# A change to a kernel

A Trainium2 kernel in raw Bass. Each change is traced through the code before it is run; then its result is given, and at the end why.

## The inputs

From the reference program:

~~~python
D_MODEL = 1024
BATCH = 1
SEQ = 256
DEPTH = 2
HEAD_DIM = 64
ROPE_THETA = 500000.0
ROT_DIM = HEAD_DIM // 4
GRID_W = 64
EPS = 1e-6
NEG_INF = -1e30
QBLK = 128
A_HEADS = 3 * D_MODEL // (4 * HEAD_DIM)
A_WIDTH = A_HEADS * HEAD_DIM
A_PATTERNS = ((128, 1), (512, 4), (2048, 16))
B_GROUP_DIM = 64
B_GROUPS = D_MODEL // (4 * B_GROUP_DIM)
B_WIDTH = B_GROUPS * B_GROUP_DIM
B_CHUNK = 128
EVEN_IN = 3 * A_WIDTH + 2 * B_WIDTH
C_HEADS = D_MODEL // (2 * HEAD_DIM)
C_Q_RANK = D_MODEL // 4
C_KV_RANK = D_MODEL // 8
C_NOPE = HEAD_DIM
C_ROPE = HEAD_DIM // 2
C_V = HEAD_DIM
D_HEADS = D_MODEL // (2 * HEAD_DIM)
D_KV_HEADS = 2
D_GROUP = D_HEADS // D_KV_HEADS
D_THETA = 10000.0
ODD_IN = C_Q_RANK + C_KV_RANK + C_ROPE + (D_HEADS + 2 * D_KV_HEADS) * HEAD_DIM
N_EXPERTS = 16
EC_FACTOR = 2
EXPERT_FF = 512
N_Q_HEADS = 8
N_KV_HEADS = 2
GROUP = N_Q_HEADS // N_KV_HEADS
WINDOW = 128
ATTN_BLOCK = WINDOW
Q_WIDTH = N_Q_HEADS * HEAD_DIM
KV_WIDTH = N_KV_HEADS * HEAD_DIM
def setup_inputs(seed=0):
    out = dict(first_inputs(seed))
    for name, value in second_inputs(seed + 1).items():
        if name != "x":
            out[name + "_2"] = value
    return out
def setup_inputs(seed=0):
    import zlib
    import numpy as np
    out = dict(_drawn_inputs(seed))
    spreads = {}
    factors = {'even_gmlp_norm': 2.966,
     'even_b_spatial': 2.881,
     'odd_cq_norm': 8.0,
     'odd_ckv_norm': 8.0,
     'odd_dq_norm': 8.0,
     'odd_dk_norm': 8.0,
     'norm_ffn1_2': 4.677,
     'norm_mix_2': 3.495,
     'norm_ffn2_2': 5.541,
     'attn_sinks_2': 18.126,
     'conv_ln_g_2': 22.343,
     'conv_ln_b_2': 23.126,
     'gate_a_b_2': 51.319,
     'gate_x_b_2': 33.801,
     'norm_final_2': 22.141,
     'conv_b_b_2': 8.0,
     'lru_conv_b_2': 4.944,
     'rel_bias_2': 3.226}
    for name, (base, spread) in spreads.items():
        noise = np.random.default_rng([zlib.crc32(name.encode()), seed]).standard_normal(out[name].shape)
        drawn = base * np.exp(spread * noise) if base else spread * noise
        out[name] = jnp.asarray(drawn.astype(out[name].dtype))
    for name, factor in factors.items():
        out[name] = (out[name] * factor).astype(out[name].dtype)
    return out
~~~

## The kernel

This version passes the check below. Parts that the changes do not touch are left out, as marked.

~~~python
from contextlib import ExitStack
import concourse.bass as bass
import numpy as np
from concourse import mybir
F32 = mybir.dt.float32
F32R = mybir.dt.float32r
ACT = mybir.ActivationFunctionType
ALU = mybir.AluOpType
AX = mybir.AxisListType
P = 128
T = 256
NT = T // P
D = 1024
KD = D // P
SLOT = 4096
# ... lines 16 to 21 left out
FT = FF // P
UNITS = 3 * FT
UNIT = SLOT // 4
NEAR = 64
SPLIT = 4
HD = 64
A_HEADS, C_HEADS, G_HEADS, S_HEADS = 12, 8, 8, 8
# ... lines 29 to 47 left out
    at, out = 0, {}
# ... lines 49 to 55 left out
def build(nc, stream, ahead, params, consts, buckets, final_rows, x_in, out):
    ctx = ExitStack()
    with ctx:
# ... lines 59 to 75 left out
        stat = sb("stat", [P, 256])
        kept_base = nc.sbuf_base
        kept_slot = sb("kept_slot", [P, SLOT])
        bank = [ctx.enter_context(nc.psum_tensor(f"bank{i}", [P, 512], F32)) for i in range(8)]
# ... lines 80 to 87 left out
        def region(at, shape):
            n = int(np.prod(shape))
            ap = W[:, at:at + n]
            if len(shape) == 2:
                return ap.rearrange("p (a b) -> p a b", a=shape[0])
            if len(shape) == 3:
                return ap.rearrange("p (a b c) -> p a b c", a=shape[0], b=shape[1])
            return ap
        def part(name, base, at, shape, past=0):
            return nc.alloc_sbuf_tensor_at(name, [P] + shape, F32R, offset=base + 4 * at + past)
        hT_hi = part("hT_hi", hT_base, 0, [KD, T])
        norm_lo, cat_lo = part("norm_lo", cat_base, 0, [KD, T]), part("cat_lo", xn_base, 0, [KD, T])
        near_both = nc.alloc_sbuf_tensor_at("near_both", [P, 2, KD, T], F32R, offset=hT_base - NEAR)
        near_lo, near_hi = near_both[:, 0, :, :], near_both[:, 1, :, :]
        act_hi, act_lo = (part(name, work_base, at, [2, T], NEAR) for name, at in (("act_hi", 3072), ("act_lo", 3584)))
        unit_hi, unit_lo = part("unit_hi", work_base, 5632, [SPLIT, UNIT]), part("unit_lo", work_base, 9728, [SPLIT, UNIT])
        rec_units = [[part(f"rec_unit{b}_{i}", base, at + i * UNIT, [UNIT]) for i in range(2)]
# ... lines 105 to 111 stand in the diff
        x_loaded = [sem("x0_loaded"), sem("x1_loaded")]
        first_in = [sem(f"first{u}_in") for u in range(3)]
# ... lines 114 to 130 left out
        turn_src = sem("turn_src")
# ... lines 132 to 139 left out
        squared = sem("squared")
        heads_out = sem("heads_out")
# ... lines 142 to 167 left out
        unit_used = sem("unit_used")
# ... lines 169 to 257 left out
        A_GROUPS = pair_groups([(lambda t, b=b: uA[:, t, A_QK + b * P:A_QK + (b + 1) * P], P, qkA[b]) for b in range(12)])
        uC = region(0, (NT, 1280))
# ... lines 260 to 266 stand in the diff
        row_scale = xnf[:, 0:T]
        cT = xnf[:, 0:768].rearrange("p (k t) -> p k t", k=3)
# ... lines 269 to 273 left out
        C1_GROUPS = [
            ([(uC[:, t, k * P:(k + 1) * P], k * T + t * P, P, P) for k in range(2) for t in range(NT)],
             [(cT[:, k, :], (P, k * T, T), cg[:, k:k + 1]) for k in range(2)]),
            ([(uC[:, t, 256:384], t * P, P, P) for t in range(NT)], [(cT[:, 2, :], (P, 0, T), cg[:, 2:3])]),
# ... lines 278 to 335 left out
        TURNS, TURN_AT = [], {}
# ... lines 337 to 344 left out
        TURN_DONE, totals = [], {}
        for name, (first, end) in TURN_AT.items():
# ... lines 347 to 350 left out
        def turn_pe(pe, name, lo=0, hi=None):
            first, end = TURN_AT[name]
            for g in range(first + lo, end if hi is None else first + hi):
                if g >= 4:
                    pe.wait_ge(*TURN_DONE[g - 4])
                for src, at, rows, cols in TURNS[g][0]:
                    out = bank[g % 4][0:rows, at:at + cols]
                    if name == "s1" and g == end - 1:
                        last = nc.tensor.matmul(out, src, flip, start=True, stop=True)
                    else:
                        last = nc.tensor.transpose(out, src, ident)
                last.then_inc(turned, 1)
        def turn_evac(eng, which, name, lo=0, hi=None):
            first, end = TURN_AT[name]
            for g in range(first + lo, end if hi is None else first + hi):
                if g % 2 != which:
                    continue
                eng.wait_ge(turned, g + 1)
                for dst, (rows, at, n), gain in TURNS[g][1]:
                    src = bank[g % 4][0:rows, at:at + n]
                    if which == 0:
                        last = nc.scalar.activation(dst, src, ACT.Copy, scale=1.0 if gain is None else gain)
                    elif gain is None:
                        last = nc.vector.tensor_copy(dst, src)
                    else:
                        last = nc.vector.tensor_scalar(dst, src, gain, None, ALU.mult)
                last.then_inc(turn_out[which], 1)
# ... lines 378 to 384 left out
        def split_evac(eng, which, name, j):
            g = TURN_AT[name][0] + j - CAT_FROM.get(name, 0)
            if which == 0:
                eng.wait_ge(turned, g + 1)
            else:
                eng.wait_ge(turn_hi, TURN_DONE[g][1])
            left_lo = cat_lo if name.startswith("cat") else norm_lo
            for kk in range(2):
                k = 2 * j + kk
                src = split_bank(name, g)[:, kk * T:(kk + 1) * T]
                if name in NEAR_TURNS:
                    high, low = near(near_hi, k), near(near_lo, k)
                else:
                    high, low = hT_hi[:, k, :], left_lo[:, k, :]
                gain = None if name.startswith("cat") else gains[:, int(name[1:]), k:k + 1]
                if which == 0:
                    last = nc.scalar.activation(high, src, ACT.Copy, scale=1.0 if gain is None else gain)
                elif gain is None:
                    last = nc.vector.tensor_tensor(low, src, high.bitcast(F32), ALU.subtract)
                else:
                    last = nc.vector.scalar_tensor_tensor(low, src, gain, high.bitcast(F32), ALU.mult,
                                                          ALU.subtract)
            last.then_inc(turn_lo if which else turn_hi, 1)
        def turns_out(eng, name):
            first, end = TURN_AT[name]
            for g in range(max(first, end - 2), end):
                eng.wait_ge(*TURN_DONE[g])
# ... lines 412 to 414 left out
            return max(3 * f, 1)
        def down_unit(f):
# ... lines 417 to 423 stand in the diff
        def low_count(name, u):
            return sum(1 for i in range(u + 1) if not slot_end(name, i))
        FOLLOWS_UNITS = ("ffn1", "ffn2")
        UNIT_BASE, LOW_BASE = {}, {}
        for name in STAGE_UNITS:
            UNIT_BASE[name] = sum(STAGE_UNITS[i] for i in UNIT_BASE)
            LOW_BASE[name] = sum(low_count(i, STAGE_UNITS[i] - 1) for i in LOW_BASE)
        def raw_unit(name, u):
# ... lines 432 to 439 stand in the diff
            return unit_hi[:, buffer(name, u), :]
        def low_buf(name, u):
            if name in ("r_in", "r_out"):
                return rec_units[(u + (16 if name == "r_out" else 0)) % 3][1][:, :]
            return unit_lo[:, buffer(name, u), :]
        def split_high(act, name, u, it=0):
            n = START[name] + u // 4
            if name == "a_in" and u < 3:
                act.wait_ge(first_in[u], 16)
            elif u % 4 == 0 or (name == "a_in" and u == 3):
                act.wait_ge(slot_in[n % RING], 16 * (n // RING + 1) + 16 * it)
            if u >= depth(name) or name in FOLLOWS_UNITS or name == "r_out":
                act.wait_ge(unit_used, UNIT_BASE[name] + u - depth(name) + 1 + PASS_UNITS * it)
            nc.scalar.activation(high_buf(name, u), raw_unit(name, u), ACT.Copy).then_inc(hi_done, 1)
        def split_low(v, name, u, it=0):
            n = START[name] + u // 4
            v.wait_ge(hi_done, UNIT_BASE[name] + u + 1 + PASS_UNITS * it)
            low = nc.vector.tensor_tensor(low_buf(name, u), raw_unit(name, u), high_buf(name, u).bitcast(F32),
                                          ALU.subtract)
            low.then_inc(slot_used[n % RING] if slot_end(name, u) else lo_done, 1)
        def high_ready(pe, name, u, it=0):
            pe.wait_ge(hi_done, UNIT_BASE[name] + u + 1 + PASS_UNITS * it)
        def low_ready(pe, name, u, it=0):
            n = START[name] + u // 4
            if slot_end(name, u):
                pe.wait_ge(slot_used[n % RING], n // RING + 1 + it)
            else:
                pe.wait_ge(lo_done, LOW_BASE[name] + low_count(name, u) + (PASS_UNITS - RING) * it)
# ... lines 468 to 470 left out
        def left_ready(pe, name, j):
# ... lines 472 to 476 left out
            else:
                pe.wait_ge(*TURN_DONE[TURN_AT[turns][0] + j - TURNED_FROM.get(turns, 0)])
        def plain(n, width, last=True):
# ... lines 480 to 508 left out
        def proj_bank(m, t):
            return bank[(4 if split_stage(m) else 0) + 2 * t + m % 2]
        def freed(m, t):
            return sum(1 for i in range(m + 1) if i not in UNCOUNTED and not (i in LAST_ADDS and (t == 1 or split_stage(i)[0] in TAILS)))
        def proj_pe(pe, name):
            for m in range(*PROJ_AT[name]):
                n, tiles, rhs, lhs, width, last_use = PROJ[m]
                loaded(pe, n)
                for t in range(NT):
                    if m >= 2 and m not in (PROJ_AT["c_up"][0], PROJ_AT["c_up"][0] + 1):
                        ge(pe, proj_free[t], freed(m - 2, t))
                    for k in range(tiles):
                        mm = nc.tensor.matmul(proj_bank(m, t)[:, 0:width], lhs(k, t), rhs(k),
                                              start=(k == 0), stop=(k == tiles - 1))
                    if t == 1 and last_use:
# ... lines 524 to 531 stand in the diff
                width = PROJ[m][4]
                for t in range(NT):
                    if m >= 2:
                        ge(pe, proj_free[t], freed(m - 2, t))
                if m in LAST_ADDS and name in TAILS and name != "r_out":
                    for t in range(NT):
                        for j in range(4):
                            u = 4 * (m - first) + j
                            high = high_buf(name, u).rearrange("p (k c) -> p k c", k=2)
                            low = low_buf(name, u).rearrange("p (k c) -> p k c", k=2)
                            high_ready(pe, name, u)
                            low_ready(pe, name, u)
                            for kk in range(2):
                                for left, right in ((left_hi, high), (left_lo, high), (left_hi, low)):
                                    mm = nc.tensor.matmul(proj_bank(m, t)[:, 0:width],
# ... lines 547 to 549 left out
                                                          skip_group_check=True)
                            if t == 1:
                                mm.then_inc(unit_used, 1)
# ... lines 553 to 557 left out
                for j in range(4):
                    u = 4 * (m - first) + j
                    high = high_buf(name, u).rearrange("p (k c) -> p k c", k=2)
                    low = low_buf(name, u).rearrange("p (k c) -> p k c", k=2)
# ... lines 562 to 564 left out
                    if name == "r_out" and u == 7:
                        low_ready(pe, name, u)
                        for t in range(NT):
# ... lines 568 to 572 left out
                            mm.then_inc(unit_used if t else tail_done, 1)
# ... lines 574 to 581 left out
                    for kk in range(2):
                        for t in range(NT):
                            mm = nc.tensor.matmul(proj_bank(m, t)[:, 0:width], left_hi[:, 2 * j + kk, t * P:(t + 1) * P],
                                                  low[:, kk, 0:width], start=False, stop=(j == 3 and kk == 1),
                                                  skip_group_check=True)
                    mm.then_inc(unit_used, 1)
                    if after is not None:
                        after(m - first, j)
        def split_proj(eng, which, name, dst=None, midway=None, after=None, among=None, evac=None, factor=None):
            first, end = PROJ_AT[name]
            part_of = split_low if which else split_high
            for j in range(4):
                if j == 2 and midway is not None:
                    midway()
                if j >= TURNED_FROM.get(SPLIT_PROJ[name], 0):
                    if evac is not None:
                        evac(eng, j)
                    elif name not in ("a_out", "s_out"):
                        split_evac(eng, which, SPLIT_PROJ[name], j)
                if j >= EARLY or name not in STAGE_AFTER.values():
                    part_of(eng, name, j)
            if factor is not None:
# ... lines 604 to 610 stand in the diff
                if dst is not None and dst(m - first) is not None:
                    proj_copy_one(eng, m, which, dst(m - first))
                if after is not None:
                    after(m - first)
# ... lines 615 to 621 stand in the diff
                eng.wait_ge(proj_done[t], sum(1 for i in range(m + 1)
                                              if not (t == 1 and PROJ[i][5]) and split_stage(i) is None))
        ROW_SCALED = {"a_in": "n0", "c_in": "n2"}
        def proj_copy_one(eng, m, t, dst, scalar=None):
            proj_out(eng, m, t)
            src = proj_bank(m, t)[:, 0:PROJ[m][4]]
# ... lines 628 to 630 left out
            row = ROW_SCALED.get(name)
# ... lines 632 to 648 left out
        def residual_add(v, name, rows_done=None):
# ... lines 650 to 786 left out
        def route_rows_pe(pe, p, q, t):
            pe.wait_ge(*(X_SOURCE[p] if t else PARTS[p][2]))
            for j in (2, 3):
                g = TURN_AT[f"n{q}"][0] + j
                pe.wait_ge(*TURN_DONE[g - 2 if t else g - 4])
# ... lines 792 to 940 left out
        def restore_pool(pool):
            pool.wait_ge(power_out, POWERS["f0"] + 1)
            pool.wait_ge(turned, TURN_AT["n4"][1])
# ... lines 944 to 950 left out
        def norm_pe(pe, q):
# ... lines 952 to 955 left out
            for g in range(first, end):
                if g >= 4:
                    pe.wait_ge(*TURN_DONE[g - 4])
# ... lines 959 to 1004 left out
        def turn_probs_pe(pe, name, i):
            g = PAIR_AT[name] + i
            pe.wait_ge(norm_done, g + 1)
            for hh in range(2):
                ge(pe, probsT_done, 2 * g - 1 + hh)
                for s in range(NT):
                    for t in range(NT):
                        mm = nc.tensor.transpose(bank[hh][:, s * T + t * P:s * T + (t + 1) * P],
                                                 PROBS[name][:, g % 3, hh, t * T + s * P:t * T + (s + 1) * P], ident)
                mm.then_inc(probs_turned, 1)
        def weigh_pe(pe, name, i):
            g, heads = PAIR_AT[name] + i, HEADS[name][2 * i:2 * i + 2]
            ge(pe, cat_low, g - 1)
            for s in range(NT):
                for hh in range(2):
                    if s == 0:
                        pe.wait_ge(probsT_done, 2 * g + hh + 1)
                    at = hh * NT * T + s * T
                    mm = nc.tensor.matmul(bank[2 + g % 2][64 * hh:64 * hh + 64, 0:T], heads[hh][2](s),
# ... lines 1024 to 1036 stand in the diff
                if i == 1 and name == "a":
                    pe.wait_ge(*TURN_DONE[TURN_AT["cat_a"][0]])
                if i >= 1:
                    weigh_pe(pe, name, i - 1)
            if before_last is not None:
                before_last()
            weigh_pe(pe, name, n - 1)
# ... lines 1044 to 1062 left out
                nc.scalar.activation(PROBS_T[name][:, g % 2, hh * 512:(hh + 1) * 512], bank[hh][:, :],
                                     ACT.Copy).then_inc(probsT_done, 1)
        def heads_hi_act(act, name, i):
# ... lines 1066 to 1075 stand in the diff
                    probsT_act(act, name, i - 1)
                if i >= 2:
                    heads_hi_act(act, name, i - 2)
            probsT_act(act, name, n - 1)
            heads_hi_act(act, name, n - 2)
            heads_hi_act(act, name, n - 1)
# ... lines 1082 to 1105 left out
        def norm_probs_dve(v, name, i):
# ... lines 1107 to 1112 left out
            for hh in range(2):
                for t in range(NT):
                    row, c = PROBS[name][:, g % 3, hh, t * T:(t + 1) * T], 2 * hh + t
                    last = nc.vector.tensor_scalar(row, row, rsum[:, c:c + 1], None, ALU.mult)
            last.then_inc(norm_done, 1)
        def heads_lo_dve(v, name, i):
            g = PAIR_AT[name] + i
# ... lines 1120 to 1126 stand in the diff
            if first is not None:
# ... lines 1128 to 1135 stand in the diff
                    heads_lo_dve(v, name, i - 2)
                if between is not None:
                    between(i)
            if last is not None:
                last(v)
            heads_lo_dve(v, name, n - 2)
            heads_lo_dve(v, name, n - 1)
        def rope(v, items, half, signal=None, at=TMP, scratch=W):
# ... lines 1144 to 1169 left out
        def a_mix_dve(v):
# ... lines 1171 to 1194 left out
            def gate_product():
                v.wait_ge(gating_done, 1)
                for g in range(4):
                    mixed = bank[0][:, g * P:(g + 1) * P].rearrange("p (t c) -> p t c", t=NT)
                    gu = gate_u[:, :, g * HD:(g + 1) * HD]
                    last = nc.vector.scalar_tensor_tensor(gu, mixed, pc("bs")[:, g:g + 1], gu, ALU.add, ALU.mult)
                last.then_inc(turn_src, 1)
            def after(c):
                if c == 1:
                    gate_norm()
                elif c == 2:
                    gate_scale()
                elif c == 3:
                    rotate()
                    gate_product()
# ... lines 1210 to 1216 stand in the diff
            nc.vector.memset(band[:, 2 * P:3 * P], 0.0)
            step(v, nc.vector.tensor_tensor(band[:, P:2 * P], band[:, P:2 * P], ident, ALU.subtract))
            step(v, nc.vector.tensor_scalar(band[:, P:2 * P], band[:, P:2 * P], TIE, -TIE, ALU.mult, ALU.add))
            split_proj(v, 1, "a_out")
            residual_add(v, "a_out", lambda: turn_evac(v, 1, "n1", 0, 2))
        def a_mix_act(act):
            def after(c):
# ... lines 1224 to 1227 left out
                elif c == 4:
# ... lines 1229 to 1232 left out
        def a_mix_pe(pe):
            def after(c, j):
# ... lines 1235 to 1244 left out
                elif c == 4:
                    pe.wait_ge(turn_src, 2)
                    turn_pe(pe, "a")
            split_proj_pe(pe, "a_in", after)
            projected(pe, "a_in")
            turns_out(pe, "a")
            def gated_turn():
                turn_pe(pe, "cat_a")
            attend_pe(pe, "a", gated_turn)
            split_proj_pe(pe, "a_out", rows_done=lambda: route_turn_pe(pe, 1, 1))
# ... lines 1255 to 1260 stand in the diff
            def latents():
                v.wait_ge(proj_free[0], freed(C_IN, 0))
                v.wait_ge(proj_free[1], freed(C_IN, 1))
                for t in range(NT):
                    for i, cols in enumerate((slice(0, 256), slice(256, 384))):
                        last = nc.vector.tensor_tensor_reduce(xnf[:, 768 + 384 * t + cols.start:768 + 384 * t + cols.stop], uC[:, t, cols],
                                                              uC[:, t, cols], 1.0, 0.0, ALU.mult, ALU.add,
                                                              stat[:, 80 + 2 * i + t:81 + 2 * i + t])
                step(v, last)
                nc.vector.tensor_scalar(stat[:, 80:82], stat[:, 80:82], 1.0 / 256, EPS, ALU.mult, ALU.add)
                nc.vector.tensor_scalar(stat[:, 82:84], stat[:, 82:84], 1.0 / 128, EPS, ALU.mult,
                                        ALU.add).then_inc(power_in, 1)
                for t in range(NT):
                    rope(v, [(uC[:, t, 384:416].unsqueeze(1), ropeC[:, 0, t, :], ropeC[:, 1, t, :])], 16, at=1536 + 64 * t, scratch=xnf)
                for t in range(NT):
                    nc.vector.tensor_copy(kc[:, t, :, HD:C_DIM],
                                          uC[:, t, 384:416].unsqueeze(1).to_broadcast([P, C_HEADS, C_DIM - HD]))
                v.wait_ge(power_out, POWERS["latents"] + 1)
                for t in range(NT):
                    nc.vector.tensor_scalar(uC[:, t, 0:256], uC[:, t, 0:256], stat[:, 104 + t:105 + t], None, ALU.mult)
                    last = nc.vector.tensor_scalar(uC[:, t, 256:384], uC[:, t, 256:384], stat[:, 106 + t:107 + t], None,
                                                   ALU.mult)
                last.then_inc(turn_src, 1)
# ... lines 1284 to 1290 stand in the diff
            def head_rope(t, lo, hi):
                rope(v, [(uC[:, t, lo:hi].rearrange("p (h c) -> p h c", c=HD), ropeD[:, 0, t, :], ropeD[:, 1, t, :])],
                     16, at=768, scratch=xnf)
            def queries():
                for t in range(NT):
                    gained(t, 1)
                v.wait_ge(squared, 2)
                step(v, nc.vector.tensor_reduce(stat[:, 84:100], sq_q.rearrange("p t (h c) -> p (t h) c", c=HD), AX.X,
                                                ALU.add))
                nc.vector.tensor_scalar(stat[:, 84:100], stat[:, 84:100], 1.0 / HD, EPS, ALU.mult,
                                        ALU.add).then_inc(power_in, 1)
                v.wait_ge(heads_out, NT)
                head_rope(0, 512, 1024)
                v.wait_ge(proj_free[0], freed(C_IN + 3 + 1, 0))
                v.wait_ge(proj_free[1], freed(C_IN + 3 + 1, 1))
# ... lines 1306 to 1325 stand in the diff
                v.wait_ge(power_out, POWERS["heads_k"] + 1)
                for t in range(NT):
                    for b in range(4):
                        at = 1024 + (b // 2) * HD
                        last = nc.vector.tensor_scalar(dkk[:, t, b, :], uC[:, t, at:at + HD],
# ... lines 1331 to 1339 stand in the diff
                    split_evac(eng, 1, "n2", j)
# ... lines 1341 to 1354 stand in the diff
                    if c == 2:
                        last = nc.scalar.activation(uC[:, t, 1152:1280], src[:, P:2 * P], ACT.Copy, scale=rs)
                    last.then_inc(squared, 1)
            def after(c):
                if c == 1:
                    squares(1)
                    for m in range(*PROJ_AT["c_up"]):
                        if m == PROJ_AT["c_up"][1] - 1:
# ... lines 1363 to 1379 stand in the diff
                if c == 1 and j == 2:
                    pe.wait_ge(turn_src, 3)
                    turn_pe(pe, "c1")
# ... lines 1383 to 1399 stand in the diff
        def moe_slots(n0, e, first):
            back = sum(1 for at in HELD if not first or at < (e, 0))
# ... lines 1402 to 1409 left out
        route_bank = [[bank[4 + 2 * t + PROJ_AT[name][0] % 2] for t in range(NT)] for name in ("a_out", "c_out")]
        rank_bank = [[bank[5 + 2 * t - PROJ_AT[name][0] % 2] for t in range(NT)] for name in ("a_out", "c_out")]
# ... lines 1412 to 1417 left out
        def moe_pe(pe, l, n0):
# ... lines 1419 to 1425 left out
            for k in range(4):
                if k % 2 == 0:
                    pe.wait_ge(*TURN_DONE[turns + k // 2])
# ... lines 1429 to 1431 left out
            for t in range(NT):
                for k in range(4, KD):
                    if t:
                        pe.wait_ge(*TURN_DONE[turns + k // 2])
# ... lines 1436 to 1463 left out
            def group(g, first, final=False):
                seen = 4 * l + g
                later = 0 if first else 32 * (g - 1)
                for e in range(GRP):
# ... lines 1468 to 1480 left out
                    for half, n in enumerate((na, nb)):
# ... lines 1482 to 1484 left out
                        for kk in range(4):
                            for j in range(4):
                                mm = nc.tensor.matmul(bank[4 + e % 2][32 * j:32 * j + 32, 0:256],
# ... lines 1488 to 1490 left out
                                                      skip_group_check=True)
# ... lines 1492 to 1512 left out
                    for j in range(4):
# ... lines 1514 to 1517 left out
                        for i in range(4):
                            mm = nc.tensor.matmul(bank[7][32 * i:32 * i + 32, 0:256],
                                                  actT_e[:, e % 2, j * CAP:(j + 1) * CAP],
                                                  w[:, j, i * 256:(i + 1) * 256], start=(j == 0), stop=(j == 3),
                                                  skip_group_check=True)
# ... lines 1523 to 1536 left out
                for i in range(4):
                    half, t = divmod(i, 2)
                    mm = nc.tensor.matmul(bank[2 * t + half][:, :], pcur[:, t * P:(t + 1) * P],
                                          ybuf[:, half * 512:(half + 1) * 512], start=first, stop=True,
                                          skip_group_check=True)
# ... lines 1542 to 1709 left out
        def ffn_pe(pe, i):
# ... lines 1711 to 1714 left out
            def hidden(f, u, which, it):
                out = hidden_bank(f, which)[:, 0:T]
                high, low = parts(u)
# ... lines 1718 to 1724 left out
                mm.then_inc(unit_used, 1)
            def first_hidden():
                units = [(hidden_bank(0, which)[:, 0:T], *parts(u)) for which, u in enumerate((gate_unit(0), up_unit(0)))]
                def by_high(j):
                    pe.wait_ge(turn_hi, TURN_DONE[first + j][1])
# ... lines 1730 to 1733 left out
                def by_low(j):
                    pe.wait_ge(*TURN_DONE[first + j])
                    for k in (2 * j, 2 * j + 1):
                        for out, high, low in units:
                            mm = nc.tensor.matmul(out, high[:, k, :], near(near_lo, k), start=False, stop=(k == KD - 1))
                            if k == KD - 1:
                                mm.then_inc(unit_used, 1)
# ... lines 1741 to 1771 left out
            def down(f, it=0):
                u = down_unit(f)
                high, low = high_buf(name, u), low_buf(name, u)
                high_ready(pe, name, u, it)
                pe.wait_ge(ffn_act, base + f + 1 + PASS * it)
                if f == FT - 1:
                    low_ready(pe, name, u, it)
                    for i, (t, cols) in enumerate(FFN_ORDER[name]):
# ... lines 1780 to 1785 left out
                        mm.then_inc(unit_used if i == 3 else tail_done, 1)
# ... lines 1787 to 1801 left out
                mm.then_inc(unit_used, 1)
# ... lines 1803 to 1840 left out
        def ffn_dve(v, i):
            base, name = FT * i, f"ffn{i}"
            def scaled(f, which, it=0):
                u, out = (up_unit(f), up_f) if which else (gate_unit(f), silu_f)
                v.wait_ge(unit_used, UNIT_BASE[name] + u + 1 + PASS_UNITS * it)
                nc.vector.tensor_tensor(out[:, f % 2, :], hidden_bank(f, which)[:, 0:T], row_scale,
                                        ALU.mult).then_inc(ffn_scaled, 1)
            def product(f, it=0):
                if f >= 2:
                    v.wait_ge(unit_used, UNIT_BASE[name] + down_unit(f - 2) + 1 + PASS_UNITS * it)
# ... lines 1851 to 1884 left out
            for i, (t, cols) in enumerate(FFN_ORDER[name]):
                if i == 3:
                    v.wait_ge(unit_used, UNIT_BASE[name] + UNITS)
# ... lines 1888 to 1897 left out
        def s_mix_pe(pe):
            n0 = START["s_in"]
            places = [(n0, 0, P), (n0, 2 * P, 3 * P), (n0 + 1, 0, P), (n0 + 1, 2 * P, 3 * P)]
            for c, (n, av, ag) in enumerate(places):
# ... lines 1902 to 1904 left out
                for at, col in ((0, av), (T, ag)):
                    for k in range(KD):
                        if c == 0 and at == 0 and k % 2 == 0:
                            pe.wait_ge(*TURN_DONE[TURN_AT["n5"][0] + k // 2])
# ... lines 1909 to 1921 left out
            pe.wait_ge(wide_dve, 4)
            projected(pe, "s_in")
# ... lines 1924 to 1930 stand in the diff
            attend_pe(pe, "s")
            pe.wait_ge(conv_done, 1)
# ... lines 1933 to 1936 left out
            first, end = PROJ_AT["s_out"]
            for u, (c, j) in enumerate(MIXED_UNITS):
                high = high_buf("s_out", u).rearrange("p (k c) -> p k c", k=2)
                low = low_buf("s_out", u).rearrange("p (k c) -> p k c", k=2)
# ... lines 1941 to 1949 left out
                if (c, j) == MIXED_UNITS[-1]:
                    low_ready(pe, "s_out", u)
                    for t in range(NT):
                        for kk in range(2):
                            for left, right in ((hT_hi, high), (cat_lo, high), (hT_hi, low)):
                                mm = nc.tensor.matmul(proj_bank(first + c, t)[:, :], left[:, 2 * j + kk, t * P:(t + 1) * P],
                                                      right[:, kk, :], start=False, stop=(kk == 1 and right is low),
                                                      skip_group_check=True)
                        mm.then_inc(unit_used if t else tail_done, 1)
# ... lines 1959 to 1962 left out
                for kk in range(2):
                    for t in range(NT):
                        for left in (hT_hi, cat_lo):
                            nc.tensor.matmul(proj_bank(first + c, t)[:, :], left[:, 2 * j + kk, t * P:(t + 1) * P],
                                             high[:, kk, :], start=(j == 0 and kk == 0 and left is hT_hi), stop=False,
                                             skip_group_check=True)
# ... lines 1969 to 1973 left out
                mm.then_inc(unit_used, 1)
# ... lines 1975 to 2020 left out
        def s_mix_dve(v):
# ... lines 2022 to 2062 left out
            last.then_inc(turn_src, 1)
            turn_evac(v, 1, "s1")
            v.wait_ge(rows_in, 32)
            between = [107, 114, 120, 126, 128]
# ... lines 2067 to 2092 left out
        def conv_low(v, j):
            g = TURN_AT["cat_s"][0] + j - 2
            v.wait_ge(turn_hi, TURN_DONE[g][1])
            nc.vector.tensor_tensor(cat_lo[:, 2 * j:2 * j + 2, :], silu_s[:, 2 * j - 4:2 * j - 2, :],
                                    hT_hi[:, 2 * j:2 * j + 2, :].bitcast(F32), ALU.subtract).then_inc(turn_lo, 1)
# ... lines 2098 to 2100 left out
        def r_mix_pe(pe):
            turns = TURN_AT["n8"][0]
            def halves(g):
                for i in range(2):
                    u, out = 2 * g + i, bank[(g + 4) % 8][:, i * T:(i + 1) * T]
                    high = high_buf("r_in", u).rearrange("p (k c) -> p k c", k=KD)
                    low = low_buf("r_in", u).rearrange("p (k c) -> p k c", k=KD)
                    high_ready(pe, "r_in", u)
                    for k in range(KD):
                        if u == 0 and k % 2 == 0:
                            pe.wait_ge(*TURN_DONE[turns + k // 2])
# ... lines 2112 to 2116 left out
                    mm.then_inc(unit_used, 1)
# ... lines 2118 to 2142 left out
        def r_mix_act(act):
# ... lines 2144 to 2152 left out
            for g in range(4):
                act.wait_ge(unit_used, UNIT_BASE["r_in"] + 2 * g + 2)
# ... lines 2155 to 2159 left out
        def r_gelu_act(act, g):
            act.wait_ge(unit_used, UNIT_BASE["r_in"] + 2 * g + 10)
# ... lines 2162 to 2507 left out
def weight_stream(i):
    s = np.zeros((N_SLOTS, P, SLOT), np.float32)
    ahead = np.zeros((2 * AHEAD, P, SLOT), np.float32)
    def put(n, pieces):
        w, at = s[n].reshape(P, KD, 512), 0
        for m in pieces:
            w[:, :, at:at + m.shape[1]] = m.reshape(KD, P, -1).transpose(1, 0, 2)
            at += m.shape[1]
# ... lines 2516 to 2518 left out
    def experts(name, l):
        for e in range(E):
# ... lines 2521 to 2530 left out
            three[2].reshape(P, 4, D)[:] = i["moe_w_down"][l, e].reshape(4, P, D).transpose(1, 0, 2)
    def ffn(name, g, u, d):
        cut = lambda m, f: m[:, f * P:(f + 1) * P].reshape(KD, P, P).transpose(1, 0, 2).reshape(P, UNIT)
# ... lines 2534 to 2537 left out
        for n, m in enumerate(units):
            s[START[name] + n // 4][:, (n % 4) * UNIT:(n % 4 + 1) * UNIT] = m
    wide("a_in", np.roll(i["even_w_in"][0], 512, 1))
    wide("a_out", i["even_w_out"][0])
    experts("moe0", 0)
# ... lines 2543 to 2549 stand in the diff
    wide("c_out", i["odd_w_out"][0])
    experts("moe1", 1)
    ffn("ffn0", i["ffn1_wg_2"][0], i["ffn1_wu_2"][0], i["ffn1_wd_2"][0])
    w, n = i["even_w_in_2"][0], START["s_in"]
    a, g = (lambda c: w[:, 768 + c * P:896 + c * P]), (lambda c: w[:, 1280 + c * P:1408 + c * P])
    put(n, [a(0), g(0), a(1), g(1)])
    put(n + 1, [a(2), g(2), a(3), g(3)])
    put(n + 2, [w[:, 0:512]])
    put(n + 3, [w[:, 512:768]])
    w = i["even_w_out_2"][0].reshape(4, 2, P, 2, 512).transpose(3, 0, 2, 1, 4)
# ... lines 2560 to 2590 left out
~~~

## The check

Each version is built for the chip and then run in the instruction-level simulator with its race detector on. The run must end, and the outputs must be finite and agree with the reference within bounds. A version can fail by a data race, a semaphore race, a deadlock, NaN or inf, wrong values, a read of memory that it has not written, or a refusal by the build. The simulator fills memory that was never written with NaN and refuses most reads of bytes that still belong to an earlier tile. The race detector takes semaphore waits and drains, with what follows from them, as order. Queue order serves between TensorE's matmuls and transposes, except in the row-tile case below; on another engine it does not order a compute instruction's write after an earlier compute instruction's read, whatever the distance. It also counts as data races, when nothing orders them, two engines on one PSUM bank and 32-partition quadrant, reads included; two matmuls from different row tiles of one tiling mode into one bank and quadrant; and two Pool instructions in which different Q7 cores both read or both write the same 16 partitions, the cores being counted from each operand's start partition. A wait on an engine's compute instruction covers its earlier compute instructions. Most reads of SBUF or PSUM bytes last written under another tensor's name are refused, padding included.

## Change 1, to the kernel above

~~~diff
--- before.py
+++ after.py
@@ -105,7 +105,7 @@
                      for b, (base, at) in enumerate(((kept_base, 0), (kept_base, 2 * UNIT), (work_base, 12352)))]
         rec_left = part("rec_left", work_base, 2048, [KD, T])
         TMP = 14848 - 3072
-        PROBS = {"a": region(8704, (3, 2, NT * T)), "c": region(9728, (3, 2, NT * T)), "s": region(TMP, (3, 2, NT * T))}
+        PROBS = {"a": region(8704, (3, 2, NT * T)), "c": region(2560, (3, 2, NT * T)), "s": region(TMP, (3, 2, NT * T))}
         PROBS_T = {"a": region(11776, (2, 2 * NT * T)), "s": region(9728, (2, 2 * NT * T)), "c": cat}
         const_in = sem("const_in")
         params_in = sem("params_in")
@@ -260,7 +260,7 @@
         upq = region(2560, (NT, 768))
         kc = region(4096, (NT, C_HEADS, C_DIM))
         vC = region(13824, (NT, 512))
-        qcT = region(5632, (C_HEADS, T))
+        qcT = region(11776, (C_HEADS, T))
         kcT = region(7680, (C_HEADS, T))
         dT = [uC[:, b % 2, 512 + b // 2 * T:512 + (b // 2 + 1) * T] if b < 4 else uC[:, b % 2, 0:T] for b in range(6)]
         xnf = xn[:, :, :].rearrange("p a b -> p (a b)")
@@ -417,7 +417,7 @@
             return min(3 * f + 4, UNITS - 1)
         PASS = 8
         PASS_UNITS = 3 * PASS
-        STAGE_UNITS = {"a_in": 24, "a_out": 8, "c_in": 12, "c_out": 8, "ffn0": UNITS, "s_out": 8, "ffn1": UNITS,
+        STAGE_UNITS = {"a_in": 24, "a_out": 8, "c_in": 10, "c_out": 8, "ffn0": UNITS, "s_out": 8, "ffn1": UNITS,
                        "ffn2": UNITS, "r_in": 16, "r_out": 8, "ffn3": UNITS}
         def slot_end(name, u):
             return u % 4 == 3 or u == STAGE_UNITS[name] - 1
@@ -432,8 +432,9 @@
             return slot(START[name] + u // 4)[:, (u % 4) * UNIT:(u % 4 + 1) * UNIT]
         def depth(name):
             return 3 if name in ("r_in", "r_out") else SPLIT
+        FIRST_BUF = {"s_out": 2, "ffn1": 2}
         def buffer(name, u):
-            return (u if name == "ffn3" else UNIT_BASE[name] + u) % SPLIT
+            return (FIRST_BUF.get(name, 0) + u) % SPLIT
         def high_buf(name, u):
             if name in ("r_in", "r_out"):
                 return rec_units[(u + (16 if name == "r_out" else 0)) % 3][0][:, :]
@@ -524,8 +525,10 @@
                         release(mm, n)
                     else:
                         mm.then_inc(proj_done[t], 1)
-        def split_proj_pe(pe, name, after=None, rows_done=None):
+        def split_proj_pe(pe, name, after=None, rows_done=None, chunks=None):
             first, end = PROJ_AT[name]
+            if chunks is not None:
+                end = first + chunks
             left_lo = norm_lo if name in ("a_in", "c_in") else cat_lo
             left_hi = rec_left if name == "r_out" else hT_hi
             for m in range(first, end):
@@ -604,7 +607,7 @@
                 factor(eng)
             for m in range(first, end):
                 if m + 1 < end:
-                    for j in range(4):
+                    for j in range(min(4, STAGE_UNITS[name] - 4 * (m + 1 - first))):
                         part_of(eng, name, 4 * (m + 1 - first) + j)
                         if among is not None:
                             among(m - first, j)
@@ -615,7 +618,7 @@
         def proj_out(eng, m, t):
             if split_stage(m):
                 name, c = split_stage(m)
-                eng.wait_ge(unit_used, UNIT_BASE[name] + (6 + 2 * c if name == "s_out" else 4 * c + 4))
+                eng.wait_ge(unit_used, UNIT_BASE[name] + (6 + 2 * c if name == "s_out" else min(4 * c + 4, STAGE_UNITS[name])))
             elif t == 1 and PROJ[m][5]:
                 used(eng, PROJ[m][0])
             else:
@@ -1024,13 +1027,15 @@
                                           PROBS_T[name][:, g % 2, at:at + T], start=(s == 0), stop=(s == NT - 1),
                                           skip_group_check=True)
             mm.then_inc(heads_done, 1)
-        def attend_pe(pe, name, between=None, before_last=None):
+        def attend_pe(pe, name, between=None, before_last=None, keys_turn=None):
             n = PAIRS[name]
             scores_pe(pe, name, 0)
             scores_pe(pe, name, 1)
             if between is not None:
                 between()
             for i in range(n):
+                if i == 2 and keys_turn is not None:
+                    keys_turn()
                 if i + 2 < n:
                     scores_pe(pe, name, i + 2)
                 turn_probs_pe(pe, name, i)
@@ -1066,10 +1071,12 @@
             g = PAIR_AT[name] + i
             act.wait_ge(heads_done, g + 1)
             nc.scalar.activation(hT_hi[:, i, :], bank[2 + g % 2][:, 0:T], ACT.Copy).then_inc(cat_hi, 1)
-        def attend_act(act, name, between=None):
+        def attend_act(act, name, between=None, after_second=None):
             n = PAIRS[name]
             for i in range(n):
                 exp_act(act, name, i)
+                if i == 1 and after_second is not None:
+                    after_second()
                 if i == 0 and between is not None:
                     between()
                 if i >= 1:
@@ -1120,7 +1127,7 @@
             v.wait_ge(cat_hi, g + 1)
             nc.vector.tensor_tensor(cat_lo[:, i, :], bank[2 + g % 2][:, 0:T], hT_hi[:, i, :].bitcast(F32),
                                     ALU.subtract).then_inc(cat_low, 1)
-        def attend_dve(v, name, between=None, last=None, first=None, divided=None):
+        def attend_dve(v, name, between=None, last=None, first=None, divided=lambda i: None):
             n = PAIRS[name]
             masked_dve(v, name, 0)
             masked_dve(v, name, 1)
@@ -1128,8 +1135,7 @@
                 first()
             for i in range(n):
                 norm_probs_dve(v, name, i)
-                if i == 0 and divided is not None:
-                    divided()
+                divided(i)
                 if i + 2 < n:
                     masked_dve(v, name, i + 2)
                 if i >= 2:
@@ -1210,7 +1216,10 @@
                 elif c == 4:
                     turn_evac(v, 1, "a")
             split_proj(v, 1, "a_in", a_in_dst(1), after=after, factor=lambda eng: row_stats_dve(eng, "n0"))
-            attend_dve(v, "a", divided=lambda: split_evac(v, 1, "cat_a", 3))
+            def divided(i):
+                if i == 0:
+                    split_evac(v, 1, "cat_a", 3)
+            attend_dve(v, "a", divided=divided)
             nc.vector.memset(band[:, 0:P], -TIE)
             step(v, nc.vector.memset(band[:, 2 * P:3 * P], 1.0))
             step(v, nc.vector.tensor_tensor_scan(band[:, P:2 * P], band[:, 2 * P:3 * P], ident, 0.0, ALU.mult, ALU.add))
@@ -1255,6 +1264,8 @@
         ropeC = cc("ropeC").rearrange("p (n t c) -> p n t c", n=2, t=NT)
         ropeD = cc("ropeD").rearrange("p (n t c) -> p n t c", n=2, t=NT)
         C_IN = PROJ_AT["c_in"][0]
+        def last_cols(t):
+            return bank[3][:, t * T:(t + 1) * T]
         def c_up_dst(t):
             return lambda c: (upq[:, t, 0:512], upq[:, t, 512:768], kc[:, t, :, 0:HD], vC[:, t, :])[c]
         def c_mix_dve(v):
@@ -1284,7 +1295,8 @@
             def gained(t, c):
                 at, n = (512, 512) if c == 1 else (1024, P)
                 v.wait_ge(squared, 2 * (c - 1) + t + 1)
-                gain = nc.vector.scalar_tensor_tensor(uC[:, t, at:at + n], proj_bank(C_IN + c, t)[:, 0:n],
+                src = proj_bank(C_IN + 1, t) if c == 1 else last_cols(t)
+                gain = nc.vector.scalar_tensor_tensor(uC[:, t, at:at + n], src[:, 0:n],
                                                       stat[:, RS + t:RS + t + 1], pc("dgain")[:, at - 512:at - 512 + n],
                                                       ALU.mult, ALU.mult)
                 return gain.then_inc(heads_out, 1)
@@ -1306,20 +1318,23 @@
                 for t in range(NT):
                     rope(v, [(upq[:, t, :].rearrange("p (h c) -> p h c", c=C_DIM)[:, :, HD:C_DIM], ropeC[:, 0, t, :],
                               ropeC[:, 1, t, :])], 16, turn_src if t else None, at=768 + 512 * t, scratch=xnf)
+            def query_scale():
                 v.wait_ge(turn_src, 4)
                 head_rope(1, 512, 1024)
                 v.wait_ge(power_out, POWERS["heads_q"] + 1)
                 for t in range(NT):
                     dv = uC[:, t, 512:1024].rearrange("p (h c) -> p h c", c=HD)
-                    nc.vector.tensor_tensor(dv, dv, stat[:, 108 + 8 * t:116 + 8 * t].unsqueeze(2)
-                                            .to_broadcast([P, 8, HD]), ALU.mult)
-            def keys():
+                    last = nc.vector.tensor_tensor(dv, dv, stat[:, 108 + 8 * t:116 + 8 * t].unsqueeze(2)
+                                                   .to_broadcast([P, 8, HD]), ALU.mult)
+                last.then_inc(turn_src, 1)
+            def key_sums():
                 for t in range(NT):
                     gained(t, 2)
                 step(v, nc.vector.tensor_reduce(stat[:, 100:104], sq_k.rearrange("p t (h c) -> p (t h) c", c=HD), AX.X,
                                                 ALU.add))
                 nc.vector.tensor_scalar(stat[:, 100:104], stat[:, 100:104], 1.0 / HD, EPS, ALU.mult,
                                         ALU.add).then_inc(power_in, 1)
+            def key_scale():
                 v.wait_ge(heads_out, 2 * NT)
                 for t in range(NT):
                     head_rope(t, 1024, 1152)
@@ -1331,9 +1346,12 @@
                                                        stat[:, 124 + 2 * t + b // 2:125 + 2 * t + b // 2], None, ALU.mult)
                 last.then_inc(turn_src, 1)
             def after(c):
-                (latents, queries, keys)[c]()
+                if c == 0:
+                    latents()
+                elif c == 1:
+                    queries()
             def among(c, j):
-                if c == 1 and j == 2:
+                if c == 1 and j == 1:
                     turn_evac(v, 1, "c1")
             def turned_out(eng, j):
                 if j >= EARLY:
@@ -1341,14 +1359,22 @@
             split_proj(v, 1, "c_in", lambda c: None if c else uC[:, 1, 0:416], after=after, among=among, evac=turned_out,
                        factor=lambda eng: row_stats_dve(eng, "n2"))
             turn_evac(v, 1, "c2")
-            attend_dve(v, "c", first=lambda: turn_evac(v, 1, "c3"))
+            def divided(i):
+                if i == 0:
+                    turn_evac(v, 1, "c3", 0, 2)
+                    key_sums()
+                elif i == 1:
+                    key_scale()
+                elif i == 2:
+                    turn_evac(v, 1, "c3", 2, 3)
+            attend_dve(v, "c", first=query_scale, divided=divided)
             split_proj(v, 1, "c_out")
             residual_add(v, "c_out", lambda: turn_evac(v, 1, "n3", 0, 2))
         def c_mix_act(act):
             def squares(c):
                 n = 512 if c == 1 else P
                 for t in range(NT):
-                    src = proj_bank(C_IN + c, t)
+                    src = proj_bank(C_IN + 1, t) if c == 1 else last_cols(t)
                     proj_out(act, C_IN + c, t)
                     rs = stat[:, RS + t:RS + t + 1]
                     last = nc.scalar.activation((sq_q if c == 1 else sq_k)[:, t, :], src[:, 0:n], ACT.Square, scale=rs)
@@ -1363,17 +1389,18 @@
                             act.wait_ge(*POWER_IN["heads_q"])
                         for t in range(NT):
                             proj_copy_one(act, m, t, c_up_dst(t)(m - PROJ_AT["c_up"][0]), scalar=True)
-                elif c == 2:
-                    squares(2)
             def among(c, j):
-                if c == 1 and j == 2:
+                if c == 1 and j == 1:
                     turn_evac(act, 0, "c1")
             def turned_out(eng, j):
                 if j >= EARLY:
                     split_evac(eng, 0, "n2", j)
             split_proj(act, 0, "c_in", lambda c: None if c else uC[:, 0, 0:416], after=after, among=among, evac=turned_out)
             turn_evac(act, 0, "c2")
-            attend_act(act, "c", lambda: turn_evac(act, 0, "c3"))
+            def last_heads():
+                squares(2)
+                turn_evac(act, 0, "c3")
+            attend_act(act, "c", after_second=last_heads)
             split_proj(act, 0, "c_out")
         def c_mix_pe(pe):
             def after(c, j):
@@ -1383,17 +1410,41 @@
                 elif c == 1 and j == 3:
                     turns_out(pe, "c1")
                     proj_pe(pe, "c_up")
-            split_proj_pe(pe, "c_in", after)
+            split_proj_pe(pe, "c_in", after, chunks=2)
             projected(pe, "c_up")
             pe.wait_ge(turn_src, 4)
             turn_pe(pe, "c2")
             turns_out(pe, "c2")
-            pe.wait_ge(heads_out, 2 * NT)
-            def head_turn():
+            pe.wait_ge(heads_out, NT)
+            def last_chunk():
+                for u in (8, 9):
+                    high = high_buf("c_in", u).rearrange("p (k c) -> p k c", k=4)
+                    low = low_buf("c_in", u).rearrange("p (k c) -> p k c", k=4)
+                    high_ready(pe, "c_in", u)
+                    for k in range(4):
+                        for t in range(NT):
+                            for left in (hT_hi, norm_lo):
+                                nc.tensor.matmul(last_cols(t), left[:, 4 * (u - 8) + k, t * P:(t + 1) * P], high[:, k, :],
+                                                 start=(u == 8 and k == 0 and t == 0 and left is hT_hi), stop=False,
+                                                 skip_group_check=True)
+                    low_ready(pe, "c_in", u)
+                    for k in range(4):
+                        for t in range(NT):
+                            mm = nc.tensor.matmul(last_cols(t), hT_hi[:, 4 * (u - 8) + k, t * P:(t + 1) * P], low[:, k, :],
+                                                  start=False, stop=(u == 9 and k == 3), skip_group_check=True)
+                    mm.then_inc(unit_used, 1)
+            def queries_turn():
+                last_chunk()
                 pe.wait_ge(turn_src, 5)
-                turn_pe(pe, "c3")
+                turn_pe(pe, "c3", 0, 2)
+                first = TURN_AT["c3"][0]
+                for g in (first, first + 1):
+                    pe.wait_ge(*TURN_DONE[g])
+            def keys_turn():
+                pe.wait_ge(turn_src, 6)
+                turn_pe(pe, "c3", 2, 3)
                 turns_out(pe, "c3")
-            attend_pe(pe, "c", head_turn)
+            attend_pe(pe, "c", queries_turn, keys_turn=keys_turn)
             split_proj_pe(pe, "c_out", rows_done=lambda: route_turn_pe(pe, 3, 3))
         router = pc("router").rearrange("p (l k e) -> p l k e", l=2, k=KD)
         iota = cc("iota")
@@ -1924,7 +1975,7 @@
             for t in range(NT):
                 mm = nc.tensor.matmul(bank[7][:, (1 - t) * P:(2 - t) * P], flip, uS[:, t, 640:768], start=True, stop=True)
             mm.then_inc(v_turned, 1)
-            pe.wait_ge(turn_src, 6)
+            pe.wait_ge(turn_src, 7)
             turn_pe(pe, "s1")
             turns_out(pe, "s1")
             pe.wait_ge(v_out, 1)
@@ -2543,7 +2594,9 @@
     w, n = i["odd_w_in"][0], START["c_in"]
     put(n, [w[:, 0:416]])
     put(n + 1, [w[:, 416:928]])
-    put(n + 2, [w[:, 928:1184]])
+    for j in range(2):
+        s[n + 2][:, j * UNIT:(j + 1) * UNIT].reshape(P, 4, 256)[:] = w[512 * j:512 * j + 512, 928:1184].reshape(4, P, 256)\
+            .transpose(1, 0, 2)
     n = START["c_up"]
     s[n][:, 0:1536].reshape(P, 2, 768)[:] = i["odd_w_cq_up"][0].reshape(2, P, 768).transpose(1, 0, 2)
     s[n][:, 1536:2560] = i["odd_w_ckv_up"][0].reshape(P, C_HEADS, 2, HD).transpose(0, 2, 1, 3).reshape(P, D)
~~~

### Trace

**1. The hunks.**
- `PROBS["c"]` moves from W 9728 to 2560; `qcT` from 5632 to 11776.
- `c_in` has 10 units instead of 12; `buffer` uses `FIRST_BUF`.
- `split_proj_pe` gains `chunks`; `split_proj` and `proj_out` cap at 10 units.
- - `attend_pe` and `attend_act` gain hooks, `attend_dve` now calls `divided(i)` at every i; the "a" hook is rewrapped.
- `last_cols(t)` is `bank[3][:, t*256:(t+1)*256]`, read by `gained(t, 2)` and `squares(2)`.
- `queries`/`keys` split into `query_scale` (a new `turn_src` increment), `key_sums`, `key_scale`.
- `among` fires at `j == 1`; `squares(2)` and the c3 evacuations move into attention.
- PE: `last_chunk`, `queries_turn`, `keys_turn`; the `heads_out` wait drops to `NT`.
- `s_mix_pe` waits `turn_src` 7; slot `n + 2` is laid out as two [4, 256] units.

**2. Unit buffers.** Old `UNIT_BASE`: a_in 0, a_out 24, c_in 32, c_out 44, all multiples of 4. New: c_out 42, later stages two lower, but `buffer` no longer uses the base. In c_in, units 8 and 9 take buffers 0 and 1 and wait `unit_used` ≥ 32+8−4+1 = 37 and 38, the uses of units 4 and 5. `FF` is left out. For ffn1 the old offset equals that of s_out, since s_out has 8 units, and both now get 2. ffn2 had offset 2 + `UNITS`; an s_out offset of 52 + `UNITS` ≡ 2 makes that 0, the new default. The mapping is consistent with the old one if `UNITS` ≡ 2 mod 4.

`slot_end("c_in", 9)` holds, so slot n+2 is still released once, and `low_ready(9)` waits on `slot_used`.

**3. Accumulation in bank 3.** Both t halves share the bank and all quadrants. Only the first matmul has `start` set. The Trainium skill, "PSUM — Partial Sum Buffer", gives this idiom: one `first_mm` per bank, disjoint columns, the second group overwriting where bits are clear. `t == 1` at columns 256..511 finds clear bits and overwrites. Unit u holds weight rows 512(u−8)+128k, matching `left[:, 4*(u-8)+k]`. The sum is right.

**4. Is bank 3 free before `last_chunk`?** It was last used by c_up (`proj_bank` banks 0–3) and by c2 turns on `bank[g % 4]`. `projected(pe, "c_up")` and `turns_out(pe, "c2")` precede it; the latter waits for the last group of each parity, so both evacuators are finished. No overlap there.

**5. ACT and DVE on bank 3.** In the old code `squares` and `gained` used one bank per t, so `squared` ≥ 2(c−1)+t+1 sufficed. Now both t live in bank 3.
- ACT `squares(2)`: t=0 reads columns 0..255, `squared` → 3; t=1 reads columns 256..511, `squared` → 4.
- DVE `gained(0, 2)`: `v.wait_ge(squared, 2 * (c - 1) + t + 1)` = 3, then reads `bank[3][:, 0:128]`.

Does anything else put DVE's t=0 read after ACT's t=1 reads, or the reverse? DVE's `divided(0)` runs `turn_evac(v, 1, "c3", 0, 2)` and then `key_sums()`. That evacuation waits only on `turned`, for whichever of the two groups is odd. PE's two c3 turns wait `turn_src` ≥ 5 and `TURN_DONE[g - 4]`, both c2 groups. Neither depends on `squared` 3 or 4. `norm_probs_dve(0)` can depend on ACT at most through `exp_act` of pair 0, or pair 1 at a stretch; both come before `last_heads`. Later ACT work such as `exp_act(2)` cannot be awaited there, since scores 2 come after `queries_turn`, and `queries_turn` waits for both evacuations, DVE's in `divided(0)`, which follows `norm_probs_dve(0)`, as well as ACT's.

That last chain deserves a test: PE waits `TURN_DONE` of ACT's even c3 group, which follows `squares(2)` on ACT. Does DVE inherit that before `gained(0, 2)`? Only through a PE event after `queries_turn`. DVE's waits before `key_sums` are on `turned` ≤ first+2, which PE increments before those waits. `masked_dve(2)` comes after `divided(0)`. No inheritance.

The reverse order fails too: ACT's t=1 waits only in `proj_out`, on `unit_used` ≥ 32 + min(12, 10) = 42, already met for t=0. The old link in `keys` was the same per-t wait. Line 1353 is left out, but it sits between the Square and the `c == 2` copy and ran in the passing version for distinct banks; a wait there on `heads_out` 3 is not shown.

So DVE's read of bank 3 at columns 0..127 and ACT's reads at columns 256..511 have no order between them. Both span all 128 partitions. The check counts two engines on one bank and quadrant as a data race, reads included, and the same skill page records collisions for read against read at disjoint columns. This is a race on every schedule, because the detector goes by waits, not timing.

**6. c3 turns against bank 3.** The groups use `bank[g % 4]`; `TURN_AT["c3"]` is left out. If group first or first+1 fell on bank 3, it would overwrite `last_cols` before the readers. The number cannot be formed from the printed lines. Such a fault would also be a PSUM data race.

**7. Later writers of bank 3.** `weigh_pe` writes `bank[2 + g % 2]`. `weigh_pe(0)` at i=1 waits `probsT_done` from `probsT_act(0)`, which ACT issues after `last_heads`, so ACT's reads are covered. DVE's reads: `turn_probs_pe(1)` waits `norm_done` g+1 from `norm_probs_dve(1)`, issued after `key_sums`, and precedes `weigh_pe(0)`. Covered. `heads_hi_act` writes `hT_hi` only after `heads_done`, a PE increment later than `last_chunk`'s matmuls.

**8. Deadlock?** DVE increments of `turn_src`: latents 3, rope of `upq` 4, `query_scale` 5, `key_scale` 6, s_mix 7. PE waits 4, 5, 6, 7 match. `query_scale` needs `heads_q` power, independent of `last_chunk`. ACT: `exp(1)`, then `squares(2)` needs `last_chunk`, which needs units 8 and 9, split earlier in `split_proj`. `keys_turn` at i=2 needs `key_scale` in `divided(1)`, after `norm_probs_dve(1)`; PE has by then issued scores 0–3. `key_scale` needs `heads_k` power after `key_sums`. With `among` at `j == 1`, the c1 evacuation needs PE's `after(1, 2)`, which needs only units up to 6. No cycle shows.

**9. Moved regions.** `PROBS["c"]` covers 2560..5632, over `upq` (2560..4096) and `kc` (4096..5632, with `C_DIM` 96). Both are turned in c2, and scores follow `turns_out(pe, "c2")`. `qcT` covers 11776..13824, ending at `vC`. It overlaps `unit_lo`, which starts at 9728 with 1024 words per buffer: 11776 is buffer 2, so buffers 2 and 3 are hit. Units 8 and 9 use buffers 0 and 1 (`unit_hi` 5632..7680, `unit_lo` 9728..11776), clear of `kcT` at 7680 and `qcT`. Units 6 and 7 are consumed by PE before the c2 turns. The layout holds.

**10. Weighing.** Counts, buffers, accumulation flags and wait cycles close. The fault certain on the printed lines is step 5: `gained(0, 2)` waits for `squared` 3 only, while ACT's t=1 reads of the same bank are not ordered against it. Step 6 is merely possible and of the same kind. The forecast is a PSUM bank conflict on bank 3, reported as a data race.

Verdict before the run: it fails with a data race (chance of passing: 12 in 100).

### Result

The version failed with a data race.

~~~text
PsumBankConflict: PSUM bank conflict (core 0): DVE READ(bank3) and the earlier Activation READ(bank3) both use PSUM bank 3, partitions 0-31, and nothing orders them: the earlier instruction is Activation instruction #228 and engine DVE is only synchronized with Activation instructions through #226.
Prior Instruction I-762 : ACT Activation out=[dt.float32@work_set+2432:[[14848, 128], [1, 128]]] in=[dt.float32@bank3_set+384:[[512, 128], [1, 128]], 0, dt.float32@stat_set+71:[[256, 128], [1, 1]], 0] func=ActivationFunctionType.Copy  update:S[squared]++1
Current Instruction I-2795 : DVE TensorScalarPtr wait:S[squared]>=3 out=[dt.float32@work_set+1024:[[14848, 128], [1, 128]]] in=[dt.float32@bank3_set:[[512, 128], [1, 128]], dt.float32@stat_set+70:[[256, 128], [1, 1]], dt.float32@par_set+1631:[[1983, 128], [1, 128]]] op0=AluOpType.mult reverse0=False op1=AluOpType.mult reverse1=False apply_transpose=False is_tensor_scalar_addr=False is_scalar_tensor_tensor=True is_tensor_tensor_scan=False negate_second_output=False  update:S[heads_out]++1
~~~

## Trying a fix

Step 5 found this fault. Activation #228 is the t = 1 copy in `squares(2)`, reading bank 3 at column 384 and raising `squared` to 4; the DVE instruction is `gained(0, 2)`, whose wait for 3 reaches only #226, the t = 0 copy.

~~~diff
--- before.py
+++ after.py
@@ -1295,5 +1295,5 @@
             def gained(t, c):
                 at, n = (512, 512) if c == 1 else (1024, P)
-                v.wait_ge(squared, 2 * (c - 1) + t + 1)
+                v.wait_ge(squared, t + 1 if c == 1 else 2 * NT)
                 src = proj_bank(C_IN + 1, t) if c == 1 else last_cols(t)
                 gain = nc.vector.scalar_tensor_tensor(uC[:, t, at:at + n], src[:, 0:n],
~~~

Waiting for 4 puts both `gained(t, 2)` reads after all four ACT reads of bank 3. `squares(2)` shows no wait on `heads_out`, so the longer wait closes no cycle, and `c == 1` keeps its old counts on separate banks. The remaining risk is a hidden fault: the c3 groups use `bank[g % 4]` at numbers from left-out lines, and `keys_turn` now falls between probability turns, where bank 0 or 1 may still be unread. Chance of passing: 77 in 100.

The patched version passed the check.

The run confirms that the patched version passes; it was not run on a chip. The patch cures the fault and adds no more order than the bank rule needs: `gained(0, 2)` gives up only its overlap with the t = 1 reads, which that rule forbids. The forecast's remaining risk rested on left-out turn numbers; no conflict there was reported.

## Why change 1 failed

Two engines on one bank and quadrant collide, reads included, even at disjoint columns: the check counts it, and the Trainium skill, "PSUM — Partial Sum Buffer", records it for the chip. Before the change `proj_bank(m, t)` gave each t its own bank, so a wait per t was enough. A chip would be harmed whenever the reads overlap: that page records status 1004 and wrong read data (not run for this kernel).

The trace in hindsight. Step 5 decided it, with the right pair and rule; the message confirms that no hidden wait orders them. Its sentence "Line 1353 is left out, but it sits between the Square and the `c == 2` copy" is false. Line 1353 is `rs = stat[:, RS + t:RS + t + 1]`, printed in the diff; the Square is line 1354 and `if c == 2:` follows it directly, so no hidden line could hold a wait there. The conclusion of step 5 is not affected. Step 1 is wrong that the c3 evacuations "move into attention": they already stood there, as the `between` hook of `attend_act` and the `first` hook of `attend_dve`, and the change only places them later. Nothing in the forecast rests on that.

Step 2's `UNITS` ≡ 2 mod 4 rested on the left-out `FF`, and step 6 on the left-out `TURN_AT["c3"]`. The patched version keeps those lines and passes, so neither doubt became a fault in the simulator, though the run prints neither value. Step 9's `C_DIM` of 96 is not printed as such, but it follows from printed lines: columns `HD:C_DIM` of `kc` take the 32 columns 384 to 415 of `uC`, and 64 + 32 = 96.

To carry over. When tiles that had one PSUM bank each are packed into column halves of a single bank, recheck every per-tile wait: accesses by two engines to the same bank and 32-partition quadrant must be ordered one way or the other, even when each touches only its own half of the columns.
